# A change to a kernel

A Trainium2 kernel in raw Bass. Each change is traced through the code before it is run; then its result is given, and at the end why.

## The inputs

From the reference program:

~~~python
D_MODEL = 1024
BATCH = 1
SEQ = 512
DEPTH = 1
GRID_W = 64
CTX_LEN = 256
N_MIXERS = 2
N_CONV_LAYERS = (DEPTH + N_MIXERS - 1) // N_MIXERS
N_DELTA_LAYERS = DEPTH // N_MIXERS
CONV_WIDTH = 31
DN_HEADS = 8
DN_HEAD_DIM = D_MODEL // DN_HEADS
DN_SHORT_CONV = 5
DN_CHUNK = 64
N_DIRS = 2
DN_QKV = 3 * D_MODEL
DN_IN = 4 * D_MODEL + 2 * N_DIRS * DN_HEADS
FFN_HIDDEN = 4 * D_MODEL
EPS = 1e-6
DEPTH_2 = 2
N_DIFF_HEADS = 6
DIFF_HEAD_DIM = 64
DIFF_V_DIM = 2 * DIFF_HEAD_DIM
N_FOURIER_GROUPS = 4
FOURIER_GROUP_DIM = 64
ATTN_QK_W = N_DIFF_HEADS * 2 * DIFF_HEAD_DIM
ATTN_V_W = N_DIFF_HEADS * DIFF_V_DIM
FOURIER_W = N_FOURIER_GROUPS * FOURIER_GROUP_DIM
EVEN_IN_W = 2 * ATTN_QK_W + ATTN_V_W + FOURIER_W
EVEN_MIX_W = ATTN_V_W + FOURIER_W
CONV_K = 3
N_EXPERTS = 16
EC_CAPACITY_FACTOR = 2
D_EXPERT = 1024
ROPE_BASE = 10000.0
Q_BLOCK = 128
N_EVEN = (DEPTH_2 + 1) // 2
N_ODD = DEPTH_2 // 2
_drawn_inputs = setup_inputs
def setup_inputs(seed=0):
    out = dict(first_inputs(seed))
    for name, value in second_inputs(seed + 1).items():
        if name != "x":
            out[name + "_2"] = value
    return out
def setup_inputs(seed=0):
    import zlib
    import numpy as np
    out = dict(_drawn_inputs(seed))
    spreads = {}
    factors = {'norm1_g': 8.0,
     'norm2_g': 4.751,
     'conv_b_pw1': 8.0,
     'conv_b_dw': 6.403,
     'conv_ln_g': 8.0,
     'conv_ln_b': 8.0,
     'conv_b_pw2': 6.919,
     'norm_mix_2': 4.344,
     'norm_ffn_2': 5.709,
     'attn_q_norm_2': 8.0,
     'attn_k_norm_2': 8.0,
     'lam_q2_2': 3.125,
     'lam_k2_2': 2.686,
     'attn_subln_2': 8.0}
    for name, (base, spread) in spreads.items():
        noise = np.random.default_rng([zlib.crc32(name.encode()), seed]).standard_normal(out[name].shape)
        drawn = base * np.exp(spread * noise) if base else spread * noise
        out[name] = __import__('jax').numpy.asarray(drawn.astype(out[name].dtype))
    for name, factor in factors.items():
        out[name] = (out[name] * factor).astype(out[name].dtype)
    return out
~~~

## The kernel

This version passes the check below. Parts that the changes do not touch are left out, as marked.

~~~python
from contextlib import ExitStack
import numpy as np
import concourse.bass as bass
from concourse import mybir
F32 = mybir.dt.float32
ALU = mybir.AluOpType
ACT = mybir.ActivationFunctionType
AX = mybir.AxisListType
P = 128
D = 1024
DT = D // P
N = 512
NT = N // P
# ... lines 14 to 29 left out
PAIRS = E // 2
H = N // 2
# ... lines 32 to 50 left out
COL = {}
# ... lines 52 to 74 left out
        at, w = KCOL[name]
# ... lines 76 to 100 left out
def block_kernel(nc, A, out):
# ... lines 102 to 111 left out
    def add(src, release, slot=None):
# ... lines 113 to 117 left out
        a, part = divmod(rnd, 3)
# ... lines 119 to 140 left out
    for half in range(2):
# ... lines 142 to 191 left out
    for part, half in UNITS:
# ... lines 193 to 206 left out
    for n, (src, slot) in enumerate(stream):
# ... lines 208 to 220 left out
    with ExitStack() as ctx:
        def sb(name, shape, dt=F32):
            return ctx.enter_context(nc.sbuf_tensor(name, shape, dt))
        S = {}
# ... lines 225 to 227 left out
        psum = ctx.enter_context(nc.psum_tensor("psum", [P, 8, 512], F32))
        STAT, MISC = 6, 7
        SCATTER = (6, 7, 4)
        ring = sb("ring", [P, RING * BLK])
        xT = sb("xT", [P, DT, N])
        hT = sb("hT", [P, DT, N])
# ... lines 234 to 236 left out
        cpad = sb("cpad", [P, DT, 32])
        mod_rows = sb("mod_rows", [P, N])
        mod_raw = sb("mod_raw", [P, 9, 2, 16])
        modv = sb("modv", [P, 4, 48])
        gain = sb("gain", [P, 8, DT])
        gain1 = sb("gain1", [P, DT])
        sq = sb("sq", [P, 2, N])
        rms = sb("rms", [P, N])
# ... lines 245 to 250 stand in the diff
        lam_in = sb("lam_in", [P, 4, HD])
        lam_pr = sb("lam_pr", [P, HD])
        lam = sb("lam", [P, 6])
        rw = sb("rw", [P, 2, DT, E])
        small = sb("small", [P, 32])
        logits = sb("logits", [P, NT, E])
        aff = sb("aff", [P, NT, E])
        pos = sb("pos", [P, NT, E])
        top8 = sb("top8", [E, 8])
        def const(name):
            at, w = KCOL[name]
            return K[:, at:at + w]
        ident, cos, sin = const("ident"), const("cos"), const("sin")
# ... lines 264 to 288 left out
        taps = [buf[:, :, :].rearrange("p a b -> p (a b)").rearrange("p (g c i) -> p g c i", g=ROUNDS, c=SHIFTS)
                for buf in (sq, tmp)]
# ... lines 291 to 293 left out
        hid = carve(arena, 0, 16, N)
        ctx_tok = carve(ring, 0, CT, D)
# ... lines 296 to 301 stand in the diff
        x_ms, x_rms, x_inv = (carve(ntok, 16 + 8 * m, 2, NT) for m in range(3))
        c_ms, c_rms, c_inv = (ntok[:, 40 + 2 * m:42 + 2 * m] for m in range(3))
        x_sum = [carve(arena, 10240 + N * m, N) for m in range(2)]
        x_sq = [sq[:, 0, :], sq[:, 1, :], tmp[:, 0, :], tmp[:, 1, :], carve(arena, 11264, N), carve(arena, 11776, N)]
        def mod_acc(s, q):
            if s % 2 == 0:
                return carve(arena, 10240, 4, N)[:, q, :]
            return (tmp if q < 2 else sq)[:, q % 2, :]
# ... lines 310 to 331 left out
        hsum3 = hT[:, 0:4, H:N]
# ... lines 333 to 347 left out
        for name in (
            "vec_in", "taps_in", "x_in", "ctx_in", "const_in", "const_rest", "small_in", "stored",
            "tile_done", "act_free", "dve_free", "act_link", "dve_link", "pool_link", "pads_zero",
# ... lines 351 to 356 stand in the diff
            "qk_stat", "qk_rms", "qk_normed", "qk_rot", "qk_done",
            "scores", "score_half", "neg_max", "probs", "sum_sq", "attn_ready", "attn_turned", "aT_sb", "pv_done", "o_in", "o_stat", "o_ms",
# ... lines 359 to 363 left out
            "hsum_ready", "wsum_ready", "part_done", "m1_copied", "part_read", "conv3_done", "mixed_ready",
        ):
            sem(name)
        FREE = {"act": S["act_free"], "dve": S["dve_free"]}
        def emptied(t0):
            return lambda j: (FREE[tile_free[t0 + j][0]], tile_free[t0 + j][1])
        def moe_added(layer, j):
            return S["acc_added"], 8 * (PAIRS * (layer + 1) - 1) + j + 2
# ... lines 372 to 375 left out
        def w_quarter(slot, r, c):
            return slot_ap(slot)[:, 4 * r:4 * r + 4, H * c:H * c + H]
# ... lines 378 to 389 left out
        def arrived(eng, n):
            slot, value = landed_at[n]
            eng.wait_ge(landed[slot], value)
# ... lines 393 to 400 stand in the diff
        def rows(eng, dst, src, landing="vec_in"):
# ... lines 402 to 404 left out
        def _(sp):
            def load(n):
                src, slot = stream[n]
                if prev_of[n] is not None:
# ... lines 409 to 482 left out
        def _(pool):
# ... lines 484 to 489 left out
            pool.memset(eps[:, :], EPS).then_inc(S["pads_zero"], 1)
            pool.memset(one[:, :], 1.0).then_inc(S["pads_zero"], 1)
            pool.memset(arena[:, 0:2 * UREP], 0.0).then_inc(S["pads_zero"], 1)
            def mod_bias(rnd):
                a, r = divmod(rnd, 3)
                pool.wait_ge(S["mod_raw_ready"], rnd + 1 if rnd < 3 else rnd + 2)
                bias = vecT[:, COL[f"b_mod{a}"] + 16 * r:COL[f"b_mod{a}"] + 16 * r + 16]
                slots = [1, 2] if rnd == 3 else [(0, 1, 3)[a]]
                for m, v in enumerate(slots):
                    ins = pool.tensor_tensor(modv[:, v, 16 * r:16 * r + 16], mod_raw[:, rnd, m, :], bias, ALU.add)
                    if v == slots[-1]:
                        ins.then_inc(S["mod_ready"], 1)
                    else:
# ... lines 503 to 513 stand in the diff
                    else:
                        pool.tensor_tensor(rms[:, :], rms[:, :], sq[:, g % 2, :], ALU.add).then_inc(S["sq_used"], 1)
                    pool.wait_ge(S["sq_used"], g + 1)
            made = []
            def make_gain(n, v, part, g):
                if made:
                    pool.wait_ge(S["gains"], made[-1])
                link(pool.tensor_scalar(gain1[:, :], modv[:, v, part:part + 8], 1.0, None, ALU.add))
                made.append(len(made) + 1)
                pool.tensor_tensor(gain[:, n, :], gain1[:, :], vecT[:, COL[g[0]] + g[1]:COL[g[0]] + g[1] + 8],
                                   ALU.mult).then_inc(S["gains"], 1)
# ... lines 525 to 528 left out
            pool.tensor_copy(feature_w[:, :, 0], const("ones_d")[:, 0:DT]).then_inc(S["feature_w"], 1)
# ... lines 530 to 535 left out
            for m, j in enumerate(PE_CONV):
                if m >= 2:
                    pool.wait_ge(S["tile_done"], T_CV[PE_CONV[m - 2]] + 1)
                elif m == 0:
                    pool.wait_ge(*emptied(T_TAPS)(0))
                    pool.wait_ge(S["sq_used"], DT)
# ... lines 542 to 556 left out
                    pool.tensor_tensor(gain[:, 2, :], gain[:, 2, :], final_g, ALU.mult).then_inc(S["gains"], 1)
# ... lines 558 to 592 left out
        def _(act):
# ... lines 594 to 604 left out
            for m, name in enumerate(("attn_q_norm_2", "attn_k_norm_2")):
# ... lines 606 to 609 left out
            def link(ins):
                link_n[0] += 1
                ins.then_inc(S["act_link"], 1)
# ... lines 613 to 619 stand in the diff
                    act.activation(sq[:, g % 2, 0:width], src[:, j, :], ACT.Square).then_inc(S["sq_ready"], 1)
            def root(n, width=N):
                act.wait_ge(S["sq_used"], DT * n + DT)
                if n:
# ... lines 624 to 629 stand in the diff
                    act.activation(dst[:, j, :], dst[:, j, :], func, bias=bias[:, j:j + 1]).then_inc(S["h_ready"], 1)
            def mod_row(s):
                act.wait_ge(S["mod_row"], s + 1)
                act.activation(mod_rows[:, :], psum[:, MISC, :], ACT.Copy, scale=1.0 if s < 3 else float(P))\
# ... lines 634 to 651 left out
            def pw1(j):
                for m, dst in enumerate((glu_s, glu_a)):
# ... lines 654 to 660 left out
                    act.activation(dst[:, j % 2, :], psum[:, t % 6, :], ACT.Sigmoid if m == 0 else ACT.Identity,
                                   bias=vecT[:, col:col + 1]).then_inc(FREE["act"], 1)
# ... lines 663 to 670 left out
            def conv_out(j):
                t = T_CV[j]
                act.wait_ge(S["tile_done"], t + 1)
                act.activation(cv[:, j, :], psum[:, t % 6, :], ACT.Identity,
                               bias=vecT[:, COL["b_dw"] + j:COL["b_dw"] + j + 1]).then_inc(FREE["act"], 1)
# ... lines 676 to 687 left out
            act.activation(tmp[:, 0, :], psum[:, STAT, :], ACT.Copy).then_inc(S["mean_sb"], 1)
# ... lines 689 to 693 left out
            act.wait_ge(S["gains"], 2)
            for j in range(DT):
                t = T_PW2 + j
                act.wait_ge(S["tile_done"], t + 1)
                if j >= 2:
                    act.wait_ge(S["x_pw2"], j - 1)
# ... lines 700 to 707 stand in the diff
                    p, turned, x = evacs.pop(0)
                    if turned:
# ... lines 710 to 712 left out
            def m1_copy(unit, t, part):
                act.wait_ge(S["mlp_part"], part)
                if unit:
                    act.wait_ge(FREE["dve"], tile_free[t - 1][1])
                act.activation(um, bank_pair(t + 1), ACT.Copy).then_inc(S["mlp_m1"], 1)
            def hid_square(dst, src, freed=None):
# ... lines 719 to 724 left out
                act.activation(dst, dst, ACT.Square).then_inc(S["hid_ready"], 1)
            for half in range(2):
                for v in range(4):
                    t, unit, at = T_W1[half] + 4 * v, 6 * half + v, 56 * half + 7 * v
# ... lines 729 to 731 left out
                    act.wait_ge(S["mlp_read"], 2 * unit + 2)
# ... lines 733 to 750 left out
            def x_square(dst, tile, lo, n, weighted):
                src = xT[:, tile:tile + n, lo:lo + (H if n == 2 else N)]
                if n == 1:
                    ins = act.activation(dst, xT[:, tile, :], ACT.Square,
                                         scale=vecT[:, COL["final_g"] + tile:COL["final_g"] + tile + 1] if weighted else 1.0)
                elif not weighted:
                    ins = act.activation(dst.rearrange("p (i n) -> p i n", i=2), src, ACT.Square)
                else:
                    for i in range(2):
                        ins = act.activation(dst[:, H * i:H * i + H], src[:, i, :], ACT.Square,
                                             scale=vecT[:, COL["final_g"] + tile + i:COL["final_g"] + tile + i + 1])
# ... lines 762 to 790 left out
            for m in range(4):
# ... lines 792 to 794 left out
                for i in range(2):
                    j = 2 * m + i
                    ins = act.activation(hcT[:, j, :], psum[:, (T_C + m) % 6, NC * i:NC * i + NC], ACT.Identity,
                                         scale=gain[:, 3, j:j + 1], bias=modv[:, 2, j:j + 1])
# ... lines 799 to 834 left out
            def exps(it):
# ... lines 836 to 839 left out
                for m in range(2):
                    act.activation(prob[:, 2 * b + m, :], score_set(b)[:, m, :], ACT.Exp,
                                   bias=small[:, 28 + 2 * b + m:29 + 2 * b + m],
# ... lines 843 to 854 left out
            def values_out(p):
# ... lines 856 to 858 left out
                act.activation(sq[:, 0, 0:256], psum[:, 7, 0:256], ACT.Square).then_inc(S["o_in"], 1)
# ... lines 860 to 882 left out
            def logit_parts(layer):
                act.wait_ge(S["logit_parts"], layer + 1)
                act.activation(tmp[:, 0, :], psum[:, MISC, :], ACT.Copy).then_inc(S["logit_parts_sb"], 1)
            squares(FFN0, xT, emptied(T_WO), js=range(DT - 1))
# ... lines 887 to 893 stand in the diff
                    if m == 2:
                        act.wait_ge(S["logits_ready"], layer + 1)
                        act.activation(aff[:, :, :], logits[:, :, :], ACT.Exp).then_inc(S["soft_exp"], 1)
                    half, tt = divmod(m, NT)
                    act.wait_ge(S["tile_done"], t + 1)
                    act.activation(quarters(h_tok[:, tt, half * N:(half + 1) * N]),
                                   psum[:, t % 6, :].rearrange("s (p k) -> s p k", k=4), ACT.Copy)\
                        .then_inc(FREE["act"], 1)
            def experts(layer):
                def xs_half(n):
                    act.wait_ge(S["gathered"], 2 * n + 1)
                    for fj in range(4):
                        ins = act.activation(xsT[:, fj, :], psum[:, 6, fj * P:(fj + 1) * P], ACT.Identity,
                                             bias=affine_rows[:, 2 * layer + 1, 0, fj:fj + 1],
                                             scale=affine_rows[:, 2 * layer, 0, fj:fj + 1])
# ... lines 909 to 924 left out
                first = PAIRS * layer
# ... lines 926 to 934 left out
                last = first + PAIRS - 1
                gsel_turned(last)
                turned(last)
# ... lines 938 to 947 stand in the diff
                if u:
# ... lines 949 to 961 left out
        def _(pe):
# ... lines 963 to 967 left out
            def dense(t, w, col, src, kts, width=N, start=True, stop=True, ready=None):
                bank = psum[:, t % 6, :]
                for k in range(kts):
                    if ready is not None:
                        pe.wait_ge(*(ready(k) if callable(ready) else (S[ready[0]], ready[1] + k + 1)))
# ... lines 973 to 975 left out
            def turn_tile(t, parts, ready=None):
                bank = begin(t)
                if ready is not None:
                    pe.wait_ge(*ready)
                for m, (src, p) in enumerate(parts):
                    w = src.shape[-1]
                    ins = pe.transpose(bank[0:w, m * P:m * P + p], src, ident[0:p, 0:p])
                ins.then_inc(S["tile_done"], 1)
            def norm_stat(n, width=N, js=range(DT)):
                for j in js:
                    if n and j == 0:
                        pe.wait_ge(S["rms_ready"], n)
                    g = DT * n + j
                    pe.wait_ge(S["sq_ready"], g + 1)
# ... lines 990 to 1019 stand in the diff
                    if layer == 0:
                        pe.wait_ge(S["o_ready"], HEADS)
                pe.wait_ge(*emptied((T_WO, T_OO)[layer])(js[-1]))
                for j in js:
                    q = j % 4
                    ins = pe.matmul(psum[32 * q:32 * q + E, MISC, :], rw_gain[:, layer, j, :], xT[:, j, :],
                                    start=j < 4, stop=j >= 3, skip_group_check=True)
                if js[-1] == DT - 2:
# ... lines 1028 to 1045 left out
            def x_stat(src, tile, tts, w, last=False):
                for m, tt in enumerate(tts):
# ... lines 1048 to 1051 left out
                    else:
                        ins = pe.matmul(at, src[:, P * m:P * m + P], feature_w[:, tile, :], start=False, stop=last,
                                        skip_group_check=True)
# ... lines 1055 to 1114 left out
            def pw1(j):
                w = arrived(pe, B_PW1[j // 2])
                for m in range(2):
                    t = T_PW1[j] + m
                    begin(t)
                    dense(t, w[m], (j % 2) * P, lambda k: hT[:, k, :], DT,
                          ready=("h_ready", 0) if j == 0 and m == 0 else None).then_inc(S["tile_done"], 1)
            def conv(j):
# ... lines 1123 to 1128 left out
                for g in range(ROUNDS):
                    for c in range(SHIFTS):
                        ins = pe.matmul(bank[32 * c:32 * c + 32, :, :], taps[m % 2][:, g, c, :],
                                        u[:, c, :, SHIFTS * g:SHIFTS * g + SEG], start=g == 0, stop=g == ROUNDS - 1,
                                        skip_group_check=True)
# ... lines 1134 to 1140 left out
            for m in range(4):
# ... lines 1142 to 1146 left out
                if m == 2:
                    pe.wait_ge(S["rms_ready"], 1)
# ... lines 1149 to 1162 left out
            norm_stat(LN)
            mod_gemv(2)
            for j in range(DT):
                if j == 1:
                    mod_turn(2)
                t = T_PW2 + j
                begin(t)
# ... lines 1170 to 1180 stand in the diff
            def after(slot):
                if slot in SUM_AFTER:
# ... lines 1183 to 1185 left out
            def w1_unit(half, v):
                b, t, unit, at = 8 * half + v, T_W1[half] + 4 * v, 6 * half + v, 56 * half + 7 * v
                slot = stream[B_W[b]][1]
# ... lines 1189 to 1197 stand in the diff
                pe.wait_ge(S["mlp_wsum"], 3 * b + 1)
                product(t + 3, s1, t1[0], True).then_inc(S["mlp_part"], 1)
# ... lines 1200 to 1203 left out
                product(t, s2, t2[0], True).then_inc(S["tile_done"], 1)
                after(at + 2)
                begin(t + 2)
                pe.wait_ge(S["mlp_tsum"], 12 * half + 3)
# ... lines 1208 to 1213 stand in the diff
                pe.wait_ge(S["mlp_wsum4"], b + 1)
                pe.wait_ge(S["mlp_read"], 2 * unit + 1)
                product(t + 2, w_quarter(slot, 1, 1), t4[0]).then_inc(S["tile_done"], 1)
                after(at + 5)
                pe.wait_ge(S["mlp_read"], 2 * unit + 2)
                product(t + 3, s4, hT[:, 4:8, H:N]).then_inc(S["tile_done"], 1)
                after(at + 6)
            def w2_unit(half, nh):
                t, unit, at, ts = T_W2[half] + 4 * nh, 6 * half + 4 + nh, 56 * half + 28 + 14 * nh, 12 * half + 4
# ... lines 1223 to 1226 left out
                for kq in range(2):
# ... lines 1228 to 1230 left out
                    if kq:
                        ins.then_inc(S["mlp_part"], 1)
                    after(at + kq)
                begin(t + 3)
                for kq in range(2):
                    pe.wait_ge(S["mlp_tsum"], ts + 1 + 2 * kq)
                    pe.wait_ge(S["mlp_wsum"], 3 * bs[kq] + 1)
                    product(t + 3, sums[kq][0], t1[kq], kq == 0).then_inc(S["mlp_part"], 1)
# ... lines 1239 to 1398 left out
            def values(p):
# ... lines 1400 to 1403 left out
                for k in range(6):
                    ins = pe.matmul(psum[:, 7, 0:256], vtok[:, k, h * P:(h + 1) * P],
                                    aT[:, k, 256 * half:256 * half + 256], start=k == 0, stop=k == 5,
                                    skip_group_check=True)
                ins.then_inc(S["pv_done"], 1)
            def values_stat(p):
                pe.wait_ge(S["o_in"], 2 * p + 2)
                pe.wait_ge(S["sum_sq"], 2 * p + 2)
                for q in range(4):
                    it = 2 * p + q // 2
                    at = psum[32 * q:32 * q + 32, 7, 0:64]
                    pe.matmul(at, const("ones_v")[:, 0:32], sq[:, 0, 64 * q:64 * q + 64], start=True, stop=False,
                              skip_group_check=True)
# ... lines 1417 to 1465 left out
            for j in range(DT):
# ... lines 1467 to 1470 left out
                    project(j, (0, 1, 2, 3, 4, 5))
# ... lines 1472 to 1481 stand in the diff
                        turn_tile(T_AFF[layer], [(aff[:, tt, :], P) for tt in range(NT)],
                                  ready=(S["aff_ready"], layer + 1))
                    half, tt = divmod(m, NT)
                    turn_tile(T_H[layer][m], [(xT[:, 4 * half + j, tt * P:(tt + 1) * P], P) for j in range(4)])
# ... lines 1486 to 1493 left out
            def experts(layer):
# ... lines 1495 to 1558 left out
                first = PAIRS * layer
                gather(first, 0)
                gather(first, 1)
                pe.wait_ge(S["a_ready"], 2 * first + 1)
# ... lines 1563 to 1575 left out
                last = first + PAIRS - 1
                products(PAIRS - 1, 2, 2, xsT, "up")
                pe.wait_ge(S["acc_added"], 8 * last + 1)
                turn_gsel(last)
                turn_half(last, 0)
                turn_half(last, 1)
                down(PAIRS - 1, last)
                scatter(last)
# ... lines 1584 to 1591 stand in the diff
            for u in range(len(UNITS)):
                t = T_U[u]
# ... lines 1594 to 1602 stand in the diff
                pe.wait_ge(S["wsum_ready"], 4 * u + 1)
                product(t + 3, wsum[3 * u % 4], hsum1, True).then_inc(S["part_done"], 1)
                begin(t)
                if u == 0:
                    pe.wait_ge(S["hsum_ready"], 2)
                pe.wait_ge(S["wsum_ready"], 4 * u + 3)
# ... lines 1609 to 1619 stand in the diff
                product(t + 3, wsum[(3 * u + 2) % 4], hT[:, 4:8, H:N]).then_inc(S["tile_done"], 1)
            for j in range(DT):
# ... lines 1622 to 1624 left out
                dense(t, w, (j % 4) * P, lambda k: mixed[:, k, :], DT,
                      ready=mixed_at if j == 0 else None).then_inc(S["tile_done"], 1)
# ... lines 1627 to 1636 stand in the diff
                half, tt = divmod(m, NT)
                if tt == 0:
                    pe.wait_ge(*moe_added(1, (5, 7)[half]))
                turn_tile(T_OUT + m, [(xT[:, 4 * half + j, tt * P:(tt + 1) * P], P) for j in range(4)])
        @block.vector
        def _(dve):
# ... lines 1643 to 1647 left out
            def scale(n, src, dst, gains, width=N, made=0):
                if n:
                    dve.wait_ge(S["scaled"], DT * SCALES[n])
                dve.wait_ge(S["rms_ready"], n + 1)
                link(dve.reciprocal(rstd[:, 0:width], rms[:, 0:width]))
                if made:
                    dve.wait_ge(S["gains"], made)
                for j in range(DT):
# ... lines 1656 to 1661 stand in the diff
            def w_sums_13(b):
                arrived(dve, B_W[b])
# ... lines 1664 to 1666 left out
                dve.tensor_tensor(a21, a11, a21, ALU.subtract).then_inc(S["mlp_wsum"], 1)
            def w_sums_2(b):
                s1, s2, s4 = mlp_sums(b)
                dve.wait_ge(S["mlp_wsum"], 3 * b + 1)
                dve.tensor_tensor(s2, s1, parts(b)[0], ALU.subtract).then_inc(S["mlp_wsum"], 1)
            def w_sums_4(b):
                s1, s2, s4 = mlp_sums(b)
                dve.wait_ge(S["mlp_wsum"], 3 * b + 3)
                dve.tensor_tensor(s4, parts(b)[1], s2, ALU.subtract).then_inc(S["mlp_wsum4"], 1)
            def vec(name, off=0):
                return vecT[:, COL[name] + off:COL[name] + off + 8]
            def add_to_x(t, g, j):
                dve.wait_ge(S["tile_done"], t + 1)
                dve.scalar_tensor_tensor(out=xT[:, j, :], in0=psum[:, t % 6, :], scalar=g[:, j:j + 1],
                                         in1=xT[:, j, :], op0=ALU.mult, op1=ALU.add).then_inc(FREE["dve"], 1)
# ... lines 1682 to 1684 left out
            for j in range(DT):
                dve.wait_ge(S["tile_done"], T_X + j + 1)
                dve.tensor_copy(xT[:, j, :], psum[:, (T_X + j) % 6, :]).then_inc(FREE["dve"], 1)
# ... lines 1688 to 1743 left out
            for j in range(DT):
                dve.tensor_tensor(cv[:, j, :], cv[:, j, :], tmp[:, 0, :], ALU.subtract).then_inc(S["centered"], 1)
            dve.wait_ge(S["centered"], DT)
            scale(LN, cv, hT, vec("ln_g"))
            for j in range(DT):
                dve.wait_ge(FREE["act"], tile_free[T_PW2 + j][1])
                dve.tensor_tensor(xT[:, j, :], xT[:, j, :], tmp[:, j % 2, :], ALU.add).then_inc(S["x_pw2"], 1)
                if j == 5:
                    dve.wait_ge(S["mod_row"], 3)
                    w_sums_13(0)
# ... lines 1754 to 1760 stand in the diff
                                         scale=1.0, scalar=0.0, op0=ALU.mult, op1=ALU.add,
                                         accum_out=lam[:, m:m + 1]).then_inc(S["lam_sum"], 1)
                dve.wait_ge(S["lam_sum"], m + 1)
            def mod_step(x):
# ... lines 1765 to 1771 left out
                if k == 0:
                    if x == 0:
                        dve.wait_ge(S["sq_used"], DT * NORM2 + DT)
# ... lines 1775 to 1788 left out
            def act_sums(tsum, b11, b21, b12, b22, dst, which):
                for m in which:
# ... lines 1791 to 1793 left out
                    dve.tensor_tensor(out_, a, b, ALU.subtract).then_inc(S["mlp_tsum"], 1)
            def h_parts(half, which):
                base = 12 * half
                act_sums({1: base + 1, 2: base + 2}, hT[:, 0:4, 0:H], hT[:, 4:8, 0:H], hT[:, 0:4, H:N], hT[:, 4:8, H:N],
                         (t1[0], t2[0], t3_h, t4[0]), which)
# ... lines 1799 to 1802 left out
            def gated_to_x(value, at, lo, incs=(None, None)):
                for i in range(2):
                    j = at + i
                    ins = dve.scalar_tensor_tensor(out=xT[:, j, lo:lo + H], in0=value[:, i, :], scalar=modv[:, 0, 40 + j:41 + j],
                                                   in1=xT[:, j, lo:lo + H], op0=ALU.mult, op1=ALU.add)
                    if incs[i] is not None:
# ... lines 1809 to 1823 stand in the diff
                if not last:
                    dve.wait_ge(S["mlp_part"], 22 * half + 3 * v + 2)
# ... lines 1826 to 1828 left out
                dve.wait_ge(S["mlp_m1"], unit + 1)
                dve.tensor_tensor(um, um, bank_pair(t), ALU.add).then_inc(FREE["dve"], 1)
                if last:
# ... lines 1832 to 1837 left out
                dve.wait_ge(S["mlp_part"], 22 * half + 3 * v + 3)
                dve.wait_ge(*emptied(t)(0))
                dve.tensor_tensor(u3, um, bank_pair(t + 2), ALU.add).then_inc(S["mlp_read"], 1)
                dve.wait_ge(S["mlp_read"], 2 * unit + 1)
# ... lines 1842 to 1852 left out
            def w2_outputs(half, nh):
                t, unit, part = T_W2[half] + 4 * nh, 6 * half + 4 + nh, 22 * half + 12 + 5 * nh
# ... lines 1855 to 2064 left out
            def experts(layer):
# ... lines 2066 to 2106 left out
                first = PAIRS * layer
# ... lines 2108 to 2124 left out
                last = first + PAIRS - 1
# ... lines 2126 to 2132 left out
            def w_sums(u):
# ... lines 2134 to 2136 left out
                a11, a12, a21, a22 = (w_quarter(slot, r, c) for r, c in ((0, 0), (1, 0), (0, 1), (1, 1)))
                dve.tensor_tensor(s1, a21, a22, ALU.add).then_inc(S["wsum_ready"], 1)
                dve.tensor_tensor(a21, a11, a21, ALU.subtract).then_inc(S["wsum_ready"], 1)
                dve.wait_ge(S["wsum_ready"], 4 * u + 1)
                dve.tensor_tensor(s2, s1, a11, ALU.subtract).then_inc(S["wsum_ready"], 1)
                dve.wait_ge(S["wsum_ready"], 4 * u + 3)
                dve.tensor_tensor(s4, a12, s2, ALU.subtract).then_inc(S["wsum_ready"], 1)
# ... lines 2144 to 2157 stand in the diff
                    for k in range(3):
                        at = COL["w_conv3"] + 8 * k + 4 * half + i
# ... lines 2160 to 2164 left out
            def unit_out(u):
# ... lines 2166 to 2174 left out
                dve.wait_ge(S["part_done"], 3 * u + 3)
# ... lines 2176 to 2197 left out
                if part != 1:
# ... lines 2199 to 2202 left out
                    else:
# ... lines 2204 to 2206 left out
                        dve.nop().then_inc(S["conv3_done"], 1)
                else:
                    dve.wait_ge(FREE["act"], tile_free[t + 1][1])
# ... lines 2210 to 2216 stand in the diff
            for j in range(DT):
                add_to_x(T_OO + j, modv[:, 3, 16:24], j)
            route_all(1)
            experts(1)
            for m in range(8):
                half, tt = divmod(m, NT)
                t = T_OUT + m
                dve.wait_ge(S["tile_done"], t + 1)
                dve.tensor_copy(out_tok[:, tt, half * N:(half + 1) * N], psum[:, t % 6, :]).then_inc(FREE["dve"], 1)
# ... lines 2226 to 2245 left out
~~~

## The check

Each version is built for the chip and then run in the instruction-level simulator with its race detector on. The run must end, and the outputs must be finite and agree with the reference within bounds. A version can fail by a data race, a semaphore race, a deadlock, NaN or inf, wrong values, a read of memory that it has not written, or a refusal by the build. The simulator fills memory that was never written with NaN and refuses most reads of bytes that still belong to an earlier tile. The race detector takes semaphore waits and drains, with what follows from them, as order. Queue order serves between TensorE's matmuls and transposes, except in the row-tile case below; on another engine it does not order a compute instruction's write after an earlier compute instruction's read, whatever the distance. It also counts as data races, when nothing orders them, two engines on one PSUM bank and 32-partition quadrant, reads included; two matmuls from different row tiles of one tiling mode into one bank and quadrant; and two Pool instructions in which different Q7 cores both read or both write the same 16 partitions, the cores being counted from each operand's start partition. A wait on an engine's compute instruction covers its earlier compute instructions. Most reads of SBUF or PSUM bytes last written under another tensor's name are refused, padding included.

## Change 1, to the kernel above

~~~diff
--- before.py
+++ after.py
@@ -245,6 +245,7 @@
         rstd = sb("rstd", [P, N])
         tmp = sb("tmp", [P, 2, N])
         eps = sb("eps", [P, 1])
+        n_tok = sb("n_tok", [P, 2, NT])
         ntok = sb("ntok", [P, 48])
         one = sb("one", [P, 1])
         gqk = sb("gqk", [P, 3])
@@ -296,6 +297,7 @@
         t1, t2, t4 = ([carve(ring, 2048 * m + 1024 * kq, 4, H) for kq in range(2)] for m in range(3))
         t3_h = t1[1]
         mlp_sum = [carve(ring, 6144 + 1024 * m, 4, H) for m in range(2)] + [carve(arena, 8192 + 1024 * m, 4, H) for m in range(2)]
+        late_sq = [tmp[:, 0, :], tmp[:, 1, :], rstd[:, :]]
         um = carve(K, KCOL["cos"][0], 2, H)
         u3 = carve(rstd, 0, 2, H)
         feature_w = carve(ntok, 0, DT, 2)
@@ -351,6 +353,7 @@
             "tap_pad", "taps_ready", "c_silu", "mod_part", "w2_half", "mod_row",
             "mod_row_sb", "mod_turned", "mod_raw_ready", "mod_ready",
             "sq_ready", "sq_used", "rms_ready", "scaled", "h_ready",
+            "n_ms", "n_inv", "n_wide", "half_scaled", "half_ready", "late_sq",
             "u_base", "u_ready", "u_spread", "u_own", "conv_done", "mean_done", "mean_sb", "centered",
             "x_pw2", "gains", "hid_ready", "mlp_wsum", "mlp_wsum4", "mlp_tsum", "mlp_part", "mlp_m1", "mlp_read",
             "x_mlp", "rope_in", "feature_w", "x_sq", "x_sq_used", "x_ms", "x_ms_sb", "x_rms", "x_inv", "x_wide", "x_scaled", "c_ms", "c_rms", "c_inv", "ctx_scaled", "ctx_ready", "lam_sum", "lam_exp", "qk_in",
@@ -393,8 +396,11 @@
             return slot_like(slot, stream[n][0])
         NORM1, LN, NORM2, FFN0, MIX1, FFN1 = range(6)
         MIX0 = "mix0"
-        BIASED = {NORM1: 0, LN: 1, NORM2: 2, MIX0: 3, MIX1: 4}
-        SCALES = {NORM1: 0, LN: 1, NORM2: 2, MIX0: 3, FFN0: 4, MIX1: 4, FFN1: 5}
+        BIASED = {NORM1: 0, LN: 1, MIX0: 2}
+        SCALES = {NORM1: 0, LN: 1, NORM2: 2, MIX0: 2, FFN0: 3, MIX1: 3, FFN1: 3}
+        IN_HALVES = {NORM2: 0, MIX1: 1}
+        HALF_ORDER = [(j, half) for js, half in ((0, 0), (0, 1), (4, 1), (4, 0)) for j in range(js, js + 4)]
+        SUMMED = {NORM2: DT - 1, FFN0: DT - 1, MIX1: 5, FFN1: DT - 1}
         ROUTED = (FFN0, FFN1)
         ROUTE_GAIN = (4, 6)
         ROUTE_MOD = (1, 3)
@@ -503,11 +509,13 @@
                         link(ins)
                 pool.wait_ge(S["mod_ready"], rnd + 1)
             def sum_squares(n, heads=False):
-                for j in range(1, DT - 1):
-                    g = DT * n + j
+                for j in range(1, SUMMED[n]):
+                    g = DT * n + j - (DT - SUMMED[MIX1] if n > MIX1 else 0)
                     pool.wait_ge(S["sq_ready"], g + 1)
                     if j == 1:
                         pool.wait_ge(S["scaled"], DT * SCALES[n])
+                        if n > MIX1:
+                            pool.wait_ge(S["n_ms"], 2)
                         if heads:
                             pool.wait_ge(S["o_ready"], HEADS)
                         pool.tensor_tensor(rms[:, :], sq[:, 0, :], sq[:, 1, :], ALU.add).then_inc(S["sq_used"], 2)
@@ -613,7 +621,7 @@
                 act.wait_ge(S["act_link"], link_n[0])
             def squares(n, src, ready, width=N, js=range(DT)):
                 for j in js:
-                    g = DT * n + j
+                    g = DT * n + j - (DT - SUMMED[MIX1] if n > MIX1 else 0)
                     act.wait_ge(*ready(j))
                     if g >= 2:
                         act.wait_ge(S["sq_used"], g - 1)
@@ -624,6 +632,19 @@
                     act.wait_ge(S["scaled"], DT * SCALES[n])
                 act.activation(rms[:, 0:width], psum[:, STAT, 0:width], ACT.Sqrt, bias=eps[:, 0:1])\
                     .then_inc(S["rms_ready"], 1)
+            def late_squares(ready):
+                for j in range(SUMMED[MIX1], DT):
+                    act.wait_ge(*ready(j))
+                    act.activation(late_sq[j - SUMMED[MIX1]], xT[:, j, :], ACT.Square).then_inc(S["late_sq"], 1)
+            def token_root(n):
+                act.wait_ge(S["n_ms"], IN_HALVES[n] + 1)
+                act.activation(n_tok[:, 0, :], psum[:, STAT, 0:NT], ACT.Sqrt, bias=eps[:, 0:1])\
+                    .then_inc(S["rms_ready"], 1)
+            def shift_halves(n, bias):
+                for at, (j, half) in enumerate(HALF_ORDER):
+                    act.wait_ge(S["half_scaled"], 16 * IN_HALVES[n] + at + 1)
+                    h = hT[:, j, H * half:H * half + H]
+                    act.activation(h, h, ACT.Identity, bias=bias[:, j:j + 1]).then_inc(S["half_ready"], 1)
             def shift(n, dst, bias, func=ACT.Identity):
                 for j in range(DT):
                     act.wait_ge(S["scaled"], DT * SCALES[n] + j + 1)
@@ -700,8 +721,8 @@
                 act.activation(tmp[:, j % 2, :], psum[:, t % 6, :], ACT.Identity, bias=gain[:, 7, j:j + 1],
                                scale=modv[:, 0, 16 + j:17 + j]).then_inc(FREE["act"], 1)
                 squares(NORM2, xT, lambda j: (S["x_pw2"], j + 1), js=[j])
-            root(NORM2)
-            shift(NORM2, hT, modv[:, 0, 24:32])
+            token_root(NORM2)
+            shift_halves(NORM2, modv[:, 0, 24:32])
             evacs = sorted([(p, 0, x) for p, x in SUM_AFTER.items()] + [(p, 1, x) for p, x in TURN_AFTER.items()])
             def mods_before(slot):
                 while evacs and evacs[0][0] + 1.3 < slot:
@@ -887,7 +908,7 @@
             logit_parts(0)
             squares(FFN0, xT, emptied(T_WO), js=[DT - 1])
             def softmax(layer):
-                act.wait_ge(S["sq_used"], DT * ROUTED[layer] + DT)
+                act.wait_ge(S["sq_used"], DT * ROUTED[layer] + DT - (DT - SUMMED[MIX1] if layer else 0))
                 act.activation(tok[:, 0, :], psum[:, STAT, 0:NT], ACT.Sqrt, bias=eps[:, 0:1]).then_inc(S["rms_ready"], 1)
                 act.activation(tok[:, 2, 0:1], one[:, 0:1], ACT.Exp)
                 for m, t in enumerate(T_H[layer]):
@@ -938,10 +959,11 @@
                 y_half(last)
             softmax(0)
             experts(0)
-            squares(MIX1, xT, lambda j: moe_added(0, j))
-            root(MIX1)
+            squares(MIX1, xT, lambda j: moe_added(0, j), js=range(SUMMED[MIX1]))
+            late_squares(lambda j: moe_added(0, j))
+            token_root(MIX1)
             act.wait_ge(S["mod_ready"], 9)
-            shift(MIX1, hT, modv[:, 3, 0:8])
+            shift_halves(MIX1, modv[:, 3, 0:8])
             for u, (part, half) in enumerate(UNITS):
                 t = T_U[u]
                 act.wait_ge(S["part_done"], 3 * u + 1)
@@ -990,30 +1012,34 @@
                     ins = pe.matmul(psum[:, STAT, 0:width], const("ones_d"), sq[:, g % 2, 0:width], start=j == 0,
                                     stop=j == DT - 1)
                     ins.then_inc(S["sq_used"], 1)
-            def summed_stat(n, part):
-                g = DT * n + DT - 1
+            def token_sums(src, start, stop):
+                for tt in range(NT):
+                    ins = pe.matmul(psum[:, STAT, tt:tt + 1], src[:, tt * P:(tt + 1) * P], const("ones_d")[:, 0:1],
+                                    start=start and tt == 0, stop=stop, skip_group_check=True)
+                return ins
+            def token_stat(n, part):
+                g = DT * n + DT - 1 - (DT - SUMMED[MIX1] if n > MIX1 else 0)
                 if part == 0:
                     pe.wait_ge(S["rms_ready"], n)
                     pe.wait_ge(S["sq_used"], g)
-                    pe.matmul(psum[:, STAT, :], const("ones_d"), rms[:, :], start=True, stop=False)
+                    token_sums(rms[:, :], True, False)
                 else:
                     pe.wait_ge(S["sq_ready"], g + 1)
-                    pe.matmul(psum[:, STAT, :], const("ones_d"), sq[:, g % 2, :], start=False, stop=True)\
-                        .then_inc(S["sq_used"], 1)
-            def token_stat(layer, part):
-                n = ROUTED[layer]
-                g = DT * n + DT - 1
-                if part == 0:
-                    pe.wait_ge(S["rms_ready"], n)
-                    pe.wait_ge(S["sq_used"], g)
-                else:
-                    pe.wait_ge(S["sq_ready"], g + 1)
-                src = sq[:, g % 2, :] if part else rms[:, :]
+                    token_sums(sq[:, g % 2, :], False, True).then_inc(S["sq_used"], 1)
+            def late_stat():
+                pe.wait_ge(S["rms_ready"], MIX1)
+                for m, src in enumerate(late_sq):
+                    pe.wait_ge(S["late_sq"], m + 1)
+                    token_sums(src, m == 0, False)
+                pe.wait_ge(S["sq_used"], DT * MIX1 + SUMMED[MIX1])
+                token_sums(rms[:, :], False, True).then_inc(S["n_ms"], 1)
+            def token_widen(n):
+                pe.wait_ge(S["n_inv"], IN_HALVES[n] + 1)
                 for tt in range(NT):
-                    ins = pe.matmul(psum[:, STAT, tt:tt + 1], src[:, tt * P:(tt + 1) * P], const("ones_d")[:, 0:1],
-                                    start=part == 0 and tt == 0, stop=part == 1, skip_group_check=True)
-                if part:
-                    ins.then_inc(S["sq_used"], 1)
+                    ins = pe.matmul(psum[:, MISC, tt * P:(tt + 1) * P], n_tok[:, 1, tt:tt + 1].to_broadcast([P, P]), ident,
+                                    start=True, stop=True, skip_group_check=True)
+                    if tt % 2:
+                        ins.then_inc(S["n_wide"], 1)
             def raw_logits(layer, js):
                 if js[0] == 0:
                     pe.wait_ge(S["router_gain"], layer + 1)
@@ -1170,11 +1196,15 @@
                 w = arrived(pe, B_PW2[j // 4])
                 dense(t, w, (j % 4) * P, lambda k: hT[:, k, :], DT,
                       ready=("h_ready", 8) if j == 0 else None).then_inc(S["tile_done"], 1)
-            for part in range(2):
-                summed_stat(NORM2, part)
-            def product(t, w, src, first=False):
+            token_stat(NORM2, 0)
+            token_stat(NORM2, 1)
+            pe.nop().then_inc(S["n_ms"], 1)
+            token_widen(NORM2)
+            def product(t, w, src, first=False, ready=None):
                 for i in range(2):
                     for k in range(4):
+                        if ready is not None and i == 0:
+                            pe.wait_ge(S["half_ready"], 16 * IN_HALVES[ready] + k + 1)
                         ins = pe.matmul(psum[:, t % 6, H * i:H * i + H], w[:, k, P * i:P * i + P], src[:, k, :],
                                         start=first and i == 0 and k == 0, stop=True, skip_group_check=True)
                 return ins
@@ -1189,9 +1219,8 @@
                 s1, s2, s4 = mlp_sums(b)
                 arrived(pe, B_W[b])
                 begin(t + 1)
-                if unit == 0:
-                    pe.wait_ge(S["h_ready"], 8 * BIASED[NORM2] + 4)
-                product(t + 1, w_quarter(slot, 0, 0), hT[:, 0:4, 0:H], True).then_inc(S["mlp_part"], 1)
+                product(t + 1, w_quarter(slot, 0, 0), hT[:, 0:4, 0:H], True, NORM2 if unit == 0 else None)\
+                    .then_inc(S["mlp_part"], 1)
                 after(at)
                 begin(t + 3)
                 pe.wait_ge(S["mlp_tsum"], 12 * half + 1)
@@ -1208,6 +1237,8 @@
                 product(t + 2, w_quarter(slot, 0, 1), t3_h, True).then_inc(S["mlp_part"], 1)
                 after(at + 3)
                 pe.wait_ge(S["mlp_m1"], unit + 1)
+                if unit == 0:
+                    pe.wait_ge(S["half_ready"], 16)
                 product(t + 1, w_quarter(slot, 1, 0), hT[:, 4:8, 0:H]).then_inc(S["tile_done"], 1)
                 after(at + 4)
                 pe.wait_ge(S["mlp_tsum"], 12 * half + 4)
@@ -1472,10 +1503,10 @@
                 if j == 5:
                     raw_logits(0, (0, 1, 2, 3))
             raw_logits(0, (4, 5, 6))
-            token_stat(0, 0)
+            token_stat(FFN0, 0)
             join_logits(0, 0)
             join_logits(0, 1)
-            token_stat(0, 1)
+            token_stat(FFN0, 1)
             def route(layer):
                 for m in range(8):
                     if m == 2:
@@ -1584,8 +1615,8 @@
             route(0)
             experts(0)
             pe.wait_ge(*moe_added(0, DT - 2))
-            for part in range(2):
-                summed_stat(MIX1, part)
+            late_stat()
+            token_widen(MIX1)
             oo = FIRST
             def mixed_at(k):
                 return S["mixed_ready"], k // 4 + 1
@@ -1594,9 +1625,8 @@
                 slot = stream[oo + u][1]
                 arrived(pe, oo + u)
                 begin(t + 1)
-                if u == 0:
-                    pe.wait_ge(S["h_ready"], 8 * BIASED[MIX1] + 4)
-                product(t + 1, w_quarter(slot, 0, 0), hT[:, 0:4, 0:H], True).then_inc(S["part_done"], 1)
+                product(t + 1, w_quarter(slot, 0, 0), hT[:, 0:4, 0:H], True, MIX1 if u == 0 else None)\
+                    .then_inc(S["part_done"], 1)
                 begin(t + 3)
                 if u == 0:
                     pe.wait_ge(S["hsum_ready"], 1)
@@ -1609,11 +1639,15 @@
                 product(t, wsum[(3 * u + 1) % 4], hsum2, True).then_inc(S["tile_done"], 1)
                 begin(t + 2)
                 if u == 0:
-                    pe.wait_ge(S["hsum_ready"], 4)
+                    pe.wait_ge(S["hsum_ready"], 3)
                 product(t + 2, w_quarter(slot, 0, 1), hsum3, True).then_inc(S["part_done"], 1)
                 pe.wait_ge(S["m1_copied"], u + 1)
+                if u == 0:
+                    pe.wait_ge(S["half_ready"], 32)
                 product(t + 1, w_quarter(slot, 1, 0), hT[:, 4:8, 0:H]).then_inc(S["tile_done"], 1)
                 pe.wait_ge(S["part_read"], 2 * u + 1)
+                if u == 0:
+                    pe.wait_ge(S["hsum_ready"], 4)
                 product(t + 2, w_quarter(slot, 1, 1), hsum4).then_inc(S["tile_done"], 1)
                 pe.wait_ge(S["wsum_ready"], 4 * u + 4)
                 pe.wait_ge(S["part_read"], 2 * u + 2)
@@ -1627,10 +1661,10 @@
                 if j == 5:
                     raw_logits(1, (0, 1, 2, 3))
             raw_logits(1, (4, 5, 6))
-            token_stat(1, 0)
+            token_stat(FFN1, 0)
             join_logits(1, 0)
             join_logits(1, 1)
-            token_stat(1, 1)
+            token_stat(FFN1, 1)
             route(1)
             experts(1)
             for m in range(8):
@@ -1656,6 +1690,16 @@
                     ins = dve.scalar_tensor_tensor(out=dst[:, j, :], in0=src[:, j, :], scalar=gains[:, j:j + 1],
                                                    in1=rstd[:, 0:width], op0=ALU.mult, op1=ALU.mult)
                     ins.then_inc(S["scaled"], 1)
+            def token_inverse(n):
+                dve.wait_ge(S["rms_ready"], n + 1)
+                dve.reciprocal(n_tok[:, 1, :], n_tok[:, 0, :]).then_inc(S["n_inv"], 1)
+            def scale_halves(n, gains, first, last):
+                for at in range(first, last):
+                    j, half = HALF_ORDER[at]
+                    dve.wait_ge(S["n_wide"], 2 * IN_HALVES[n] + half + 1)
+                    dve.scalar_tensor_tensor(out=hT[:, j, H * half:H * half + H], in0=xT[:, j, H * half:H * half + H],
+                                             scalar=gains[:, j:j + 1], in1=psum[:, MISC, H * half:H * half + H],
+                                             op0=ALU.mult, op1=ALU.mult).then_inc(S["half_scaled"], 1)
             def parts(b):
                 slot = stream[B_W[b]][1]
                 return [w_quarter(slot, r, c) for r, c in ((0, 0), (1, 0), (0, 1), (1, 1))]
@@ -1754,7 +1798,8 @@
                     w_sums_2(0)
                 if j == 6:
                     w_sums_4(0)
-            scale(NORM2, xT, hT, gain[:, 1, :], made=3)
+            token_inverse(NORM2)
+            dve.wait_ge(S["gains"], 3)
             dve.wait_ge(S["small_in"], 16 * 6)
             for m in range(2):
                 dve.tensor_tensor_reduce(out=lam_pr[:, :], in0=lam_in[:, 2 * m, :], in1=lam_in[:, 2 * m + 1, :],
@@ -1809,15 +1854,19 @@
                         ins.then_inc(incs[i], 1)
                     elif i:
                         link(ins)
+            scale_halves(NORM2, gain[:, 1, :], 0, 9)
+            dve.wait_ge(S["half_ready"], 8)
+            h_parts(0, (1,))
+            scale_halves(NORM2, gain[:, 1, :], 9, 16)
             def w1_outputs(half, v):
                 b, t, unit = 8 * half + v, T_W1[half] + 4 * v, 6 * half + v
                 last = v == 3
                 n = W1_STEPS[half][v]
                 if unit == 0:
-                    dve.wait_ge(S["h_ready"], 8 * BIASED[NORM2] + 4)
-                    h_parts(0, (1,))
-                    dve.wait_ge(S["h_ready"], 8 * BIASED[NORM2] + 8)
-                    h_parts(0, (2, 3, 4))
+                    dve.wait_ge(S["half_ready"], 12)
+                    h_parts(0, (2, 3))
+                    dve.wait_ge(S["half_ready"], 16)
+                    h_parts(0, (4,))
                 else:
                     mod_steps(5)
                 w_sums_13(b + 1)
@@ -2144,14 +2193,18 @@
             def h_sums():
                 b11, b21 = hT[:, 0:4, 0:H], hT[:, 4:8, 0:H]
                 b12, b22 = hT[:, 0:4, H:N], hT[:, 4:8, H:N]
-                dve.wait_ge(S["h_ready"], 8 * BIASED[MIX1] + 4)
+                scale_halves(MIX1, gain[:, 5, :], 0, 9)
+                dve.wait_ge(S["half_ready"], 24)
                 dve.tensor_tensor(hsum1, b12, b11, ALU.subtract).then_inc(S["hsum_ready"], 1)
-                dve.wait_ge(S["h_ready"], 8 * BIASED[MIX1] + 8)
+                scale_halves(MIX1, gain[:, 5, :], 9, 13)
+                dve.wait_ge(S["half_ready"], 28)
                 dve.wait_ge(S["hsum_ready"], 1)
                 dve.tensor_tensor(hsum2, b22, hsum1, ALU.subtract).then_inc(S["hsum_ready"], 1)
+                dve.tensor_tensor(hsum3, b22, b12, ALU.subtract).then_inc(S["hsum_ready"], 1)
+                scale_halves(MIX1, gain[:, 5, :], 13, 16)
+                dve.wait_ge(S["half_ready"], 32)
                 dve.wait_ge(S["hsum_ready"], 2)
                 dve.tensor_tensor(hsum4, b21, hsum2, ALU.subtract).then_inc(S["hsum_ready"], 1)
-                dve.tensor_tensor(hsum3, b22, b12, ALU.subtract).then_inc(S["hsum_ready"], 1)
             def shortconv(half):
                 for i in range(4):
                     acc = mixed[:, 4 * half + i, :]
@@ -2210,7 +2263,7 @@
             link(dve.memset(zpad[:, :, 0:1], 0.0))
             link(dve.memset(zpad[:, :, N + 1:N + 2], 0.0))
             w_sums(0)
-            scale(MIX1, xT, hT, gain[:, 5, :])
+            token_inverse(MIX1)
             h_sums()
             for u in range(len(UNITS)):
                 unit_out(u)
~~~

### Trace

1. Hunks in order.
- New SBUF tensor `n_tok` [128, 2, 4]; `late_sq` names `tmp[:,0]`, `tmp[:,1]`, `rstd`; six new semaphores.
- `BIASED`, `SCALES` renumbered; `IN_HALVES`, `HALF_ORDER`, `SUMMED` added (MIX1 sums 5 tiles).
- Pool `sum_squares`: bound `SUMMED[n]`, g lowered by 3 for n > 4, wait `n_ms` >= 2.
- ACT: `squares` and `softmax` take the same offset; `late_squares`, `token_root` (reads bank 6 into `n_tok[:,0]`), `shift_halves` replace `root` and `shift` for NORM2 and MIX1.
- PE: `token_sums` into bank 6 columns 0:4, `token_stat(n, part)`, `late_stat`, `token_widen` into bank 7; `summed_stat` removed; a `pe.nop()` raises `n_ms`; `product` waits on `half_ready`.
- DVE: `token_inverse`, `scale_halves` (reads bank 7, writes `hT`); `h_parts` and `h_sums` reordered.

2. Counts. `sq_ready` and `sq_used` stand at 16 after NORM1 and LN. NORM2 uses g = 16..23, FFN0 24..31, MIX1 32..36, FFN1 40 + j − 3 = 37..44.
- Pool for MIX1: j = 1 adds 2 (34), then 35, 36, 37. `late_stat` waits `DT * MIX1 + SUMMED[MIX1]` = 37, which matches.
- FFN1 `token_stat`: g = 47 − 3 = 44; part 0 waits `sq_used` >= 44, part 1 gives 45. `softmax(1)` waits 48 − 3 = 45.
- Parity: FFN1 starts at g = 37, slot 1, then g = 38, slot 0. Pool at j = 1 waits `sq_ready` >= 39 and adds both slots; 37 + 2 = 39. Later trips use `sq[:, g % 2, :]` on both sides.
- `scaled`: NORM1, LN and MIX0 give 8 each, so 16 before NORM2 and MIX0, 24 after. `SCALES` holds 2, 2, 3, 3, 3. The numbers agree.

3. NORM2 statistic, producer. The PE stream reads `token_stat(NORM2, 0)`, `token_stat(NORM2, 1)`, `pe.nop().then_inc(S["n_ms"], 1)`. With g = 23, part 0 waits `rms_ready` >= 2 and `sq_used` >= 23, then issues four matmuls into `psum[:, 6, 0:4]`. Part 1 waits `sq_ready` >= 24 and issues four more; the last carries `then_inc(S["sq_used"], 1)`, giving 24. `start` is set only on part 0, tt = 0, so tt = 1..3 find clear bits and overwrite, and part 1 adds. The accumulation is right.

4. NORM2 statistic, consumer. Does ACT wait for those matmuls to complete? The removed `root(NORM2)` began with `act.wait_ge(S["sq_used"], DT * n + DT)`, that is 24, the increment attached to the last matmul. The new `token_root(NORM2)` has one wait, `act.wait_ge(S["n_ms"], 1)`, before it reads `psum[:, STAT, 0:NT]`. The value 1 comes from the nop alone.
- The Trainium skill, "PSUM — Partial Sum Buffer", states that a nop is executed by the sequencer once earlier instructions are dispatched, so its increment can fire while the matmul is in flight; it names matmul, nop increment, PSUM read as the unsafe sequence.
- Is there another path? ACT's latest `sq_used` wait is in `squares` for g = 23: `g - 1` = 22, a Pool increment, earlier than either part. Its `tile_done` waits cover the PW2 tiles, which precede `token_stat`. PE places no wait on `sq_used` >= 24 ahead of the nop.
- So the eight TensorE writes to bank 6 and the ScalarE read of bank 6, all four quadrants, have no completion signal between them.

5. Does the check's rule, that a wait on an engine's compute instruction covers its earlier compute instructions, close step 4? The nop is on the PE queue but is a sequencer instruction, not one that TensorE's datapath runs. The printed `dve.nop().then_inc(S["conv3_done"], 1)` has its neighbouring lines left out, so what it covers cannot be read, and it settles nothing here. How the detector classes a nop is not printed; by the hardware rule the pair is unordered. For MIX1, `late_stat` attaches `n_ms` to the matmul itself: `token_sums(rms[:, :], False, True).then_inc(S["n_ms"], 1)`, which is a completion signal.

6. `n_tok`. ACT writes `[:,0]` and raises `rms_ready` to 3; DVE waits n + 1 = 3, writes `[:,1]`, raises `n_inv`; PE waits `n_inv` >= 1 before reading. Both planes are written under their own name before a read. For MIX1 the values are 5 and 2. Growth is 32 bytes a partition.

7. Bank 7 in `token_widen`. Does DVE read it while PE still writes? The increments fall at tt = 1 and tt = 3, so `n_wide` is 1 after columns 0:256 and 2 after 256:512. `scale_halves` at = 0 has half 0 and waits `2 * 0 + 0 + 1` = 1, then reads `psum[:, 7, 0:256]`. PE's tt = 2 and tt = 3 matmuls write columns 256:512 of the same bank on all 128 partitions, with no wait between them and tt = 1.
- For NORM2, DVE first passes `gains` >= 3, `small_in` >= 96 and the `lam_sum` pair; none comes from PE after tt = 3. Lines 1765 to 1808 are partly left out, but their printed parts are function definitions.
- For MIX1, `token_inverse(MIX1)` is followed directly by `h_sums()`, whose first wait is `n_wide` >= 3, met at tt = 1.
- The same skill page counts disjoint columns of one bank and quadrant as a collision, and the check counts it as a data race. Nothing orders reads at = 0..3 against writes tt = 2, 3. This second fault does not depend on how a nop is treated.

8. Later users of bank 7. `SUM_AFTER` and `after` are left out, as is the `mod_row(2)` placement, so the order of those accesses against `token_widen` and `scale_halves` cannot be traced.

9. `half_ready`. `HALF_ORDER`: at 0..3 are j 0..3 half 0; 4..7 are j 0..3 half 1; 8..11 are j 4..7 half 1; 12..15 are j 4..7 half 0.
- `product` waits k + 1 for `hT[:, k, 0:H]`. Value 8 covers b11 and b12; 12 covers b22; 16 covers b21. MIX1 adds 16: 24, 28, 32.
- `hsum_ready` now runs hsum1, hsum2, hsum3, hsum4; PE waits 3 for hsum3 and 4 for hsum4.
- DVE scales 0..8 before waiting for 8, and 9..15 before 12 and 16, so no cycle forms. In `h_sums` 9..12 precede 28 and 13..15 precede 32.
- `hsum3 = hT[:, 0:4, H:N]` overwrites b12 in place after `hsum_ready` >= 1, which orders it behind hsum1's read.

10. `late_sq`. ACT writes `tmp` and `rstd` after `moe_added(0, j)` for j = 5..7; PE reads each after `late_sq` >= m + 1. The earlier users of those buffers are partly left out. Pool's FFN1 rewrite of `rms` waits `n_ms` >= 2, which follows PE's read.

11. Legality. `scale_halves` takes one PSUM tensor input, which is allowed. The stationary operand `to_broadcast([P, P])` has a zero step; the Trainium skill does not say whether the build accepts it, which leaves some chance of a refusal.

12. Weighing. The counts match and no deadlock appears. First in program order is the bank 6 read in `token_root(NORM2)`, released only by a nop. Right behind it is the bank 7 overlap of DVE's half-0 reads with PE's tt = 2, 3 writes, for which no printed wait exists in either norm. Both are data races on PSUM, and the second stands even if the detector lets the first through. The forecast is a failure by data race.

Verdict before the run: it fails with a data race (chance of passing: 7 in 100).

### Result

The version failed with a data race.

~~~text
PsumBankConflict: PSUM bank conflict (core 0): Activation READ(psum) and the earlier PE WRITE(psum) both use PSUM bank 6, partitions 0-31, and nothing orders them: the earlier instruction is PE instruction #530 and engine Activation is only synchronized with PE instructions through #522.
Prior Instruction I-2503 :  PE Matmult out=[dt.float32@psum_set+3075:[[4096, 128], [1, 1]]] in=[dt.float32@K_set+128:[[2016, 128], [1, 1]], dt.float32@sq_set+896:[[1024, 128], [1, 128]]] start_tensor_calc=False stop_tensor_calc=True tile_size=(128, 128) tile_position=(0, 0)  update:S[sq_used]++1
Current Instruction I-829 : ACT Activation wait:S[n_ms]>=1 out=[dt.float32@n_tok_set:[[8, 128], [1, 4]]] in=[dt.float32@psum_set+3072:[[4096, 128], [1, 4]], dt.float32@eps_set:[[1, 128], [1, 1]], 1, 0] func=ActivationFunctionType.Sqrt  update:S[rms_ready]++1
~~~

## Trying a fix

Steps 3 and 4 found it: I-2503 is the `token_stat(NORM2, 1)` matmul that raises `sq_used`, and I-829 is the `Sqrt` in `token_root`, which waits only for `n_ms` >= 1 from the nop. Step 7's bank 7 overlap in `scale_halves` is mended too.

~~~diff
--- before.py
+++ after.py
@@ -516,5 +516,5 @@
                         pool.wait_ge(S["scaled"], DT * SCALES[n])
                         if n > MIX1:
-                            pool.wait_ge(S["n_ms"], 2)
+                            pool.wait_ge(S["n_ms"], 1)
                         if heads:
                             pool.wait_ge(S["o_ready"], HEADS)
@@ -638,5 +638,5 @@
                     act.activation(late_sq[j - SUMMED[MIX1]], xT[:, j, :], ACT.Square).then_inc(S["late_sq"], 1)
             def token_root(n):
-                act.wait_ge(S["n_ms"], IN_HALVES[n] + 1)
+                act.wait_ge(*((S["n_ms"], 1) if n == MIX1 else (S["sq_used"], DT * n + DT)))
                 act.activation(n_tok[:, 0, :], psum[:, STAT, 0:NT], ACT.Sqrt, bias=eps[:, 0:1])\
                     .then_inc(S["rms_ready"], 1)
@@ -1199,5 +1199,4 @@
             token_stat(NORM2, 0)
             token_stat(NORM2, 1)
-            pe.nop().then_inc(S["n_ms"], 1)
             token_widen(NORM2)
             def product(t, w, src, first=False, ready=None):
@@ -1697,5 +1696,5 @@
                 for at in range(first, last):
                     j, half = HALF_ORDER[at]
-                    dve.wait_ge(S["n_wide"], 2 * IN_HALVES[n] + half + 1)
+                    dve.wait_ge(S["n_wide"], 2 * IN_HALVES[n] + 2)
                     dve.scalar_tensor_tensor(out=hT[:, j, H * half:H * half + H], in0=xT[:, j, H * half:H * half + H],
                                              scalar=gains[:, j:j + 1], in1=psum[:, MISC, H * half:H * half + H],
~~~

ACT now waits for `sq_used` 24, raised by the last NORM2 matmul. Without the nop, `n_ms` rises only once, in `late_stat`, so both its waits ask for 1. DVE waits for `n_wide` 2 or 4, after all four widening matmuls, which need nothing further from DVE, so no cycle forms. The remaining risk is a hidden conflict over bank 7, `tmp` or `rstd` in left-out lines. A pass is likelier than not. Chance of passing: 73 in 100.

The patched version passed the check.

The run confirms that the patched version passes; it was not run on a chip. The patch cures the fault: ScalarE again waits for the matmul's completion. For bank 7 it gives up the overlap of DVE's half-0 scaling with PE's tt = 2 and 3. No run tested that wait alone, so its need is not proven by a run. Another place to mend, not run, would be a PE wait for `sq_used` >= 24 before the nop.

## Why change 1 failed

The deciding rule comes from the Trainium skill, "PSUM — Partial Sum Buffer": a nop runs on the sequencer once earlier instructions are dispatched, so its increment is no completion signal; one attached to the matmul or to a drain is. Before the change, `root` protected the read with its wait for `DT * n + DT`. A chip could be harmed too (not run): that page gives a collision error and wrong reads for two engines on one bank and quadrant.

The trace in hindsight. Step 4 decided it, and the result bears it out. The message settles step 5's doubt: the detector does not take the nop as covering the matmuls. Step 11's doubt is settled as far as the check goes, since `to_broadcast([P, P])` built and ran in the simulator; that says nothing of the chip. Step 7's second fault was not reported and no run tested it alone; the patched version does not have it, because `scale_halves` waits for both increments of `n_wide`. Steps 8 and 10 stopped at left-out lines, and step 7 leaned on partly left-out DVE lines for NORM2.

To carry over. When a change replaces the wait before a PSUM read, follow the new semaphore to the instruction that increments it: it must be the producing matmul, a later one or a drain, or come after a drain or a wait for such a completion. A trailing nop with no such wait or drain before it is not enough. When a reader is released after part of a bank is written, check whether TensorE still writes other columns of that bank and quadrant.
